# Dilated attention: score-block storage for the third head group and the order of the Vector engine's softmax steps

A Trainium2 kernel in raw Bass, reviewed for correctness before it was run.

## The reference

~~~python
import jax, jax.numpy as jnp
from jax import lax
import numpy as np
D_MODEL = 1024
BATCH = 1
SEQ = 512
DEPTH = 2
N_MIXERS = 2
N_HGRN_LAYERS = (DEPTH + 1) // 2
N_ATTN_LAYERS = DEPTH // 2
HGRN_EXPAND = 128
HGRN_HEADS = D_MODEL // HGRN_EXPAND
HGRN_KEY_DIM = HGRN_EXPAND
HGRN_VAL_DIM = D_MODEL // HGRN_HEADS
HGRN_QK_WIDTH = HGRN_HEADS * HGRN_KEY_DIM
HGRN_V_WIDTH = HGRN_HEADS * HGRN_VAL_DIM
HGRN_IN_WIDTH = 2 * HGRN_QK_WIDTH + 2 * HGRN_V_WIDTH
HGRN_CHUNK = 64
ATTN_HEAD_DIM = 128
DILATED_GROUPS = ((128, 1), (512, 4), (2048, 16))
HEADS_PER_GROUP = 4
N_GROUPS = len(DILATED_GROUPS)
ATTN_HEADS = HEADS_PER_GROUP * N_GROUPS
ATTN_WIDTH = ATTN_HEADS * ATTN_HEAD_DIM
ROPE_THETA = 10000.0
D_FF = ((8 * D_MODEL // 3 + 255) // 256) * 256
NORM_EPS = 1e-6
def rmsnorm(x, gain):
    xf = x.astype(jnp.float32)
    y = xf * lax.rsqrt(jnp.mean(xf * xf, axis=-1, keepdims=True) + NORM_EPS)
    return (y * gain.astype(jnp.float32)).astype(x.dtype)
def rope_tables(seq_len):
    inv_freq = 1.0 / (ROPE_THETA ** (jnp.arange(0, ATTN_HEAD_DIM, 2, dtype=jnp.float32) / ATTN_HEAD_DIM))
    pos = jnp.arange(seq_len, dtype=jnp.float32)
    ang = pos[:, None] * inv_freq[None, :]
    return jnp.cos(ang)[:, None, :], jnp.sin(ang)[:, None, :]
def apply_rope(x, cos, sin):
    xf = x.astype(jnp.float32)
    x1, x2 = jnp.split(xf, 2, axis=-1)
    out = jnp.concatenate([x1 * cos - x2 * sin, x2 * cos + x1 * sin], axis=-1)
    return out.astype(x.dtype)
def hgrn2_mixer(u, w_in, lower_bound, out_gain, w_out):
    B, S, _ = u.shape
    H, K, V, C = HGRN_HEADS, HGRN_KEY_DIM, HGRN_VAL_DIM, HGRN_CHUNK
    proj = u @ w_in
    q, f, i, g = jnp.split(proj, [HGRN_QK_WIDTH, 2 * HGRN_QK_WIDTH, 2 * HGRN_QK_WIDTH + HGRN_V_WIDTH], axis=-1)
    lb = lower_bound.astype(jnp.float32)
    forget = lb + (1.0 - lb) * jax.nn.sigmoid(f.astype(jnp.float32))
    key = 1.0 - forget
    log_f = jnp.log(forget)
    query = jax.nn.silu(q.astype(jnp.float32))
    value = i.astype(jnp.float32)
    def to_chunks(t, d):
        return t.reshape(B, S // C, C, H, d).transpose(1, 0, 3, 2, 4)
    xs = (to_chunks(query, K), to_chunks(key, K), to_chunks(value, V), to_chunks(log_f, K))
    causal = jnp.tril(jnp.ones((C, C), dtype=bool))[:, :, None]
    def chunk_step(state, inp):
        qc, kc, vc, gc = inp
        b = jnp.cumsum(gc, axis=2)
        o_inter = jnp.einsum('bhck,bhkv->bhcv', qc * jnp.exp(b), state)
        diff = b[:, :, :, None, :] - b[:, :, None, :, :]
        decay = jnp.exp(jnp.where(causal, diff, -jnp.inf))
        scores = jnp.einsum('bhtk,bhsk,bhtsk->bhts', qc, kc, decay)
        o_intra = jnp.einsum('bhts,bhsv->bhtv', scores, vc)
        b_last = b[:, :, -1, :]
        k_to_end = kc * jnp.exp(b_last[:, :, None, :] - b)
        new_state = jnp.exp(b_last)[..., None] * state + jnp.einsum('bhck,bhcv->bhkv', k_to_end, vc)
        return new_state, o_inter + o_intra
    state0 = jnp.zeros((B, H, K, V), dtype=jnp.float32)
    _, o = lax.scan(chunk_step, state0, xs)
    o = o.transpose(1, 0, 3, 2, 4).reshape(B, S, H, V)
    o = rmsnorm(o, out_gain)
    o = o * jax.nn.silu(g.astype(jnp.float32)).reshape(B, S, H, V)
    return o.reshape(B, S, H * V).astype(u.dtype) @ w_out
def dilated_window_group(q, k, v, window, dilation):
    B, S, Hg, D = q.shape
    span = window // dilation
    L = S // dilation
    nb = -(-L // span)
    Lp = nb * span
    def to_blocks(t):
        t = t.reshape(B, L, dilation, Hg, D).transpose(0, 2, 3, 1, 4)
        t = jnp.pad(t, ((0, 0), (0, 0), (0, 0), (0, Lp - L), (0, 0)))
        return t.reshape(B, dilation, Hg, nb, span, D)
    qb, kb, vb = to_blocks(q), to_blocks(k), to_blocks(v)
    def with_prev(t):
        prev = jnp.pad(t, ((0, 0), (0, 0), (0, 0), (1, 0), (0, 0), (0, 0)))[:, :, :, :-1]
        return jnp.concatenate([prev, t], axis=4)
    kw, vw = with_prev(kb), with_prev(vb)
    scores = jnp.einsum('bdhnqe,bdhnke->bdhnqk', qb, kw, preferred_element_type=jnp.float32) * (D ** -0.5)
    blk = jnp.arange(nb)[:, None, None] * span
    qpos = blk + jnp.arange(span)[None, :, None]
    kpos = blk - span + jnp.arange(2 * span)[None, None, :]
    mask = (kpos <= qpos) & (kpos >= qpos - span) & (kpos >= 0)
    scores = jnp.where(mask, scores, -jnp.inf)
    m = jnp.max(scores, axis=-1, keepdims=True)
    p = jnp.exp(scores - m)
    l = jnp.sum(p, axis=-1, keepdims=True)
    out = jnp.einsum('bdhnqk,bdhnke->bdhnqe', p, vw.astype(jnp.float32)) / l
    lse = (m + jnp.log(l))[..., 0]
    out = out.reshape(B, dilation, Hg, Lp, D)[:, :, :, :L].transpose(0, 3, 1, 2, 4).reshape(B, S, Hg, D)
    lse = lse.reshape(B, dilation, Hg, Lp)[:, :, :, :L].transpose(0, 3, 1, 2).reshape(B, S, Hg)
    return out, lse
def dilated_attention_mixer(u, w_qkv, w_out, cos, sin):
    B, S, _ = u.shape
    qkv = (u @ w_qkv).reshape(B, S, 3, ATTN_HEADS, ATTN_HEAD_DIM)
    q = apply_rope(qkv[:, :, 0], cos, sin)
    k = apply_rope(qkv[:, :, 1], cos, sin)
    v = qkv[:, :, 2]
    outs, lses = [], []
    for gi, (window, dilation) in enumerate(DILATED_GROUPS):
        hs = slice(gi * HEADS_PER_GROUP, (gi + 1) * HEADS_PER_GROUP)
        o_g, lse_g = dilated_window_group(q[:, :, hs], k[:, :, hs], v[:, :, hs], window, dilation)
        outs.append(o_g)
        lses.append(lse_g)
    o = jnp.stack(outs, axis=2)
    lse = jnp.stack(lses, axis=2)
    alpha = jax.nn.softmax(lse, axis=2)
    o = (o * alpha[..., None]).reshape(B, S, ATTN_WIDTH).astype(u.dtype)
    return o @ w_out
def swiglu_ffn(u, w_in, w_down):
    gate, up = jnp.split(u @ w_in, 2, axis=-1)
    return (jax.nn.silu(gate) * up) @ w_down
def first_inputs(seed: int = 0) -> dict:
    key = jax.random.key(seed)
    ks = jax.random.split(key, 13)
    f32 = jnp.float32
    def dense(k, shape, fan_in):
        return jax.random.normal(k, shape, f32) * (fan_in ** -0.5)
    def gain(k, shape):
        return 1.0 + 0.02 * jax.random.normal(k, shape, f32)
    return {
        "x": jax.random.normal(ks[0], (BATCH, SEQ, D_MODEL), f32),
        "norm_mix": gain(ks[1], (DEPTH, D_MODEL)),
        "norm_ffn": gain(ks[2], (DEPTH, D_MODEL)),
        "hgrn_w_in": dense(ks[3], (N_HGRN_LAYERS, D_MODEL, HGRN_IN_WIDTH), D_MODEL),
        "hgrn_lb_logits": 0.5 * jax.random.normal(ks[4], (DEPTH + 1, HGRN_QK_WIDTH), f32),
        "hgrn_out_norm": gain(ks[5], (N_HGRN_LAYERS, HGRN_VAL_DIM)),
        "hgrn_w_out": dense(ks[6], (N_HGRN_LAYERS, HGRN_V_WIDTH, D_MODEL), HGRN_V_WIDTH),
        "attn_w_qkv": dense(ks[7], (N_ATTN_LAYERS, D_MODEL, 3 * ATTN_WIDTH), D_MODEL),
        "attn_w_out": dense(ks[8], (N_ATTN_LAYERS, ATTN_WIDTH, D_MODEL), ATTN_WIDTH),
        "ffn_w_in": dense(ks[9], (DEPTH, D_MODEL, 2 * D_FF), D_MODEL),
        "ffn_w_down": dense(ks[10], (DEPTH, D_FF, D_MODEL), D_FF),
        "final_norm": gain(ks[11], (D_MODEL,)),
    }
def first_block(x, norm_mix, norm_ffn, hgrn_w_in, hgrn_lb_logits, hgrn_out_norm, hgrn_w_out,
              attn_w_qkv, attn_w_out, ffn_w_in, ffn_w_down, final_norm):
    lb_table = jnp.cumsum(jax.nn.softmax(hgrn_lb_logits.astype(jnp.float32), axis=0), axis=0)
    cos, sin = rope_tables(x.shape[1])
    h = x
    for layer in range(DEPTH):
        u = rmsnorm(h, norm_mix[layer])
        if layer % N_MIXERS == 0:
            a = layer // N_MIXERS
            mix = hgrn2_mixer(u, hgrn_w_in[a], lb_table[layer], hgrn_out_norm[a], hgrn_w_out[a])
        else:
            a = layer // N_MIXERS
            mix = dilated_attention_mixer(u, attn_w_qkv[a], attn_w_out[a], cos, sin)
        h = h + mix
        h = h + swiglu_ffn(rmsnorm(h, norm_ffn[layer]), ffn_w_in[layer], ffn_w_down[layer])
    return rmsnorm(h, final_norm)
DEPTH_2 = 1
D_RNN = D_MODEL
RG_HEADS = 4
RG_BLOCK = D_RNN // RG_HEADS
RG_C = 8.0
CONV4_WIDTH = 4
D_CONV = D_MODEL
CONV3_WIDTH = 3
D_FF_2 = ((8 * D_MODEL + 3 * 256 - 1) // (3 * 256)) * 256
PLE_DIM = 256
EPS = 1e-6
IN_SPLITS = (D_RNN, D_RNN, D_CONV, D_CONV, D_CONV, D_MODEL, D_MODEL)
W_IN = sum(IN_SPLITS)
IN_OFFSETS = tuple(int(v) for v in np.cumsum(IN_SPLITS)[:-1])
def rmsnorm_2(x, g):
    xf = x.astype(jnp.float32)
    y = xf * lax.rsqrt(jnp.mean(xf * xf, axis=-1, keepdims=True) + EPS)
    return (y * g.astype(jnp.float32)).astype(x.dtype)
def causal_depthwise_conv(x, w):
    k_w = w.shape[0]
    t = x.shape[1]
    xp = jnp.pad(x, ((0, 0), (k_w - 1, 0), (0, 0)))
    y = xp[:, 0:t] * w[0]
    for k in range(1, k_w):
        y = y + xp[:, k:k + t] * w[k]
    return y
def block_diag_linear(x, w, b):
    bsz, t, _ = x.shape
    xh = x.reshape(bsz, t, RG_HEADS, RG_BLOCK)
    y = jnp.einsum("bthi,hij->bthj", xh, w) + b
    return y.reshape(bsz, t, RG_HEADS * RG_BLOCK)
def rg_lru(x, w_r, b_r, w_i, b_i, lam):
    r = jax.nn.sigmoid(block_diag_linear(x, w_r, b_r).astype(jnp.float32))
    i = jax.nn.sigmoid(block_diag_linear(x, w_i, b_i).astype(jnp.float32))
    log_a = -RG_C * r * jax.nn.softplus(-lam.astype(jnp.float32))
    a = jnp.exp(log_a)
    mult = jnp.sqrt(-jnp.expm1(2.0 * log_a))
    u = mult * (i * x.astype(jnp.float32))
    def step(h, au):
        a_t, u_t = au
        h = a_t * h + u_t
        return h, h
    h0 = jnp.zeros((x.shape[0], x.shape[2]), jnp.float32)
    _, hs = lax.scan(step, h0, (jnp.swapaxes(a, 0, 1), jnp.swapaxes(u, 0, 1)))
    return jnp.swapaxes(hs, 0, 1).astype(x.dtype)
def hybrid_layer(x, p_i, g_mix, w_in, conv4_w, conv4_b, w_rg_r, b_rg_r, w_rg_i, b_rg_i,
                 lru_lambda, conv3_w, w_out, g_ffn, w_gate_up, w_down, g_ple, w_ple_gate, w_ple):
    h = rmsnorm_2(x, g_mix)
    z = h @ w_in
    rnn_x, rnn_y, conv_b, conv_c, conv_x, gate_rnn, gate_conv = jnp.split(z, IN_OFFSETS, axis=-1)
    rnn_x = causal_depthwise_conv(rnn_x, conv4_w) + conv4_b
    y_rnn = jax.nn.gelu(rnn_y) * rg_lru(rnn_x, w_rg_r, b_rg_r, w_rg_i, b_rg_i, lru_lambda)
    y_conv = conv_b * causal_depthwise_conv(conv_c * conv_x, conv3_w)
    merged = jax.nn.sigmoid(gate_rnn) * y_rnn + jax.nn.sigmoid(gate_conv) * y_conv
    x = x + merged @ w_out
    h = rmsnorm_2(x, g_ffn)
    g, u = jnp.split(h @ w_gate_up, 2, axis=-1)
    x = x + (jax.nn.silu(g) * u) @ w_down
    gate = jax.nn.sigmoid(rmsnorm_2(x, g_ple) @ w_ple_gate)
    x = x + gate * (p_i @ w_ple)
    return x
def second_inputs(seed: int = 0) -> dict:
    key = jax.random.key(seed)
    ks = jax.random.split(key, 20)
    def nrm(k, shape, fan_in):
        return jax.random.normal(k, shape, jnp.float32) * (fan_in ** -0.5)
    def gain(k, shape):
        return 1.0 + 0.05 * jax.random.normal(k, shape, jnp.float32)
    def bias(k, shape):
        return 0.02 * jax.random.normal(k, shape, jnp.float32)
    x = jax.random.normal(ks[0], (BATCH, SEQ, D_MODEL), jnp.float32)
    p = jax.random.normal(ks[1], (DEPTH_2, BATCH, SEQ, PLE_DIM), jnp.float32)
    g_mix = gain(ks[2], (DEPTH_2, D_MODEL))
    w_in = nrm(ks[3], (DEPTH_2, D_MODEL, W_IN), D_MODEL)
    conv4_w = nrm(ks[4], (DEPTH_2, CONV4_WIDTH, D_RNN), CONV4_WIDTH)
    conv4_b = bias(ks[5], (DEPTH_2, D_RNN))
    w_rg_r = nrm(ks[6], (DEPTH_2, RG_HEADS, RG_BLOCK, RG_BLOCK), RG_BLOCK)
    b_rg_r = bias(ks[7], (DEPTH_2, RG_HEADS, RG_BLOCK))
    w_rg_i = nrm(ks[8], (DEPTH_2, RG_HEADS, RG_BLOCK, RG_BLOCK), RG_BLOCK)
    b_rg_i = bias(ks[9], (DEPTH_2, RG_HEADS, RG_BLOCK))
    a_c = jax.random.uniform(ks[10], (DEPTH_2, D_RNN), jnp.float32, minval=0.9, maxval=0.999)
    a0 = a_c ** (1.0 / RG_C)
    lru_lambda = jnp.log(a0) - jnp.log1p(-a0)
    conv3_w = nrm(ks[11], (DEPTH_2, CONV3_WIDTH, D_CONV), CONV3_WIDTH)
    w_out = nrm(ks[12], (DEPTH_2, D_MODEL, D_MODEL), D_MODEL)
    g_ffn = gain(ks[13], (DEPTH_2, D_MODEL))
    w_gate_up = nrm(ks[14], (DEPTH_2, D_MODEL, 2 * D_FF_2), D_MODEL)
    w_down = nrm(ks[15], (DEPTH_2, D_FF_2, D_MODEL), D_FF_2)
    g_ple = gain(ks[16], (DEPTH_2, D_MODEL))
    w_ple_gate = nrm(ks[17], (DEPTH_2, D_MODEL, D_MODEL), D_MODEL)
    w_ple = nrm(ks[18], (DEPTH_2, PLE_DIM, D_MODEL), PLE_DIM)
    g_final = gain(ks[19], (D_MODEL,))
    return {"x": x, "p": p, "g_mix": g_mix, "w_in": w_in, "conv4_w": conv4_w,
            "conv4_b": conv4_b, "w_rg_r": w_rg_r, "b_rg_r": b_rg_r, "w_rg_i": w_rg_i,
            "b_rg_i": b_rg_i, "lru_lambda": lru_lambda, "conv3_w": conv3_w, "w_out": w_out,
            "g_ffn": g_ffn, "w_gate_up": w_gate_up, "w_down": w_down, "g_ple": g_ple,
            "w_ple_gate": w_ple_gate, "w_ple": w_ple, "g_final": g_final}
def second_block(x, p, g_mix, w_in, conv4_w, conv4_b, w_rg_r, b_rg_r, w_rg_i, b_rg_i,
              lru_lambda, conv3_w, w_out, g_ffn, w_gate_up, w_down, g_ple, w_ple_gate,
              w_ple, g_final):
    for i in range(DEPTH_2):
        x = hybrid_layer(x, p[i], g_mix[i], w_in[i], conv4_w[i], conv4_b[i], w_rg_r[i],
                         b_rg_r[i], w_rg_i[i], b_rg_i[i], lru_lambda[i], conv3_w[i], w_out[i],
                         g_ffn[i], w_gate_up[i], w_down[i], g_ple[i], w_ple_gate[i], w_ple[i])
    return rmsnorm_2(x, g_final)
def setup_inputs(seed=0):
    out = dict(first_inputs(seed))
    for name, value in second_inputs(seed + 1).items():
        if name != "x":
            out[name + "_2"] = value
    return out
def reference(
    x, norm_mix, norm_ffn, hgrn_w_in, hgrn_lb_logits, hgrn_out_norm, hgrn_w_out, attn_w_qkv,
    attn_w_out, ffn_w_in, ffn_w_down, final_norm, p_2, g_mix_2, w_in_2, conv4_w_2, conv4_b_2,
    w_rg_r_2, b_rg_r_2, w_rg_i_2, b_rg_i_2, lru_lambda_2, conv3_w_2, w_out_2, g_ffn_2,
    w_gate_up_2, w_down_2, g_ple_2, w_ple_gate_2, w_ple_2, g_final_2,
):
    x = first_block(
        x, norm_mix, norm_ffn, hgrn_w_in, hgrn_lb_logits, hgrn_out_norm, hgrn_w_out, attn_w_qkv,
        attn_w_out, ffn_w_in, ffn_w_down, final_norm,
    )
    return second_block(
        x, p_2, g_mix_2, w_in_2, conv4_w_2, conv4_b_2, w_rg_r_2, b_rg_r_2, w_rg_i_2, b_rg_i_2,
        lru_lambda_2, conv3_w_2, w_out_2, g_ffn_2, w_gate_up_2, w_down_2, g_ple_2, w_ple_gate_2,
        w_ple_2, g_final_2,
    )
_drawn_inputs = setup_inputs
def setup_inputs(seed=0):
    import zlib
    import numpy as np
    out = dict(_drawn_inputs(seed))
    spreads = {}
    factors = {'hgrn_out_norm': 3.08,
     'b_rg_r_2': 61.482,
     'b_rg_i_2': 32.893,
     'g_ple_2': 7.301,
     'norm_ffn': 3.586,
     'attn_w_qkv': 3.229,
     'attn_w_out': 3.226}
    for name, (base, spread) in spreads.items():
        noise = np.random.default_rng([zlib.crc32(name.encode()), seed]).standard_normal(out[name].shape)
        drawn = base * np.exp(spread * noise) if base else spread * noise
        out[name] = __import__('jax').numpy.asarray(drawn.astype(out[name].dtype))
    for name, factor in factors.items():
        out[name] = (out[name] * factor).astype(out[name].dtype)
    return out
~~~

## The kernel before

This version passed the check below.

Parts that the change does not touch are left out, as marked.

~~~python
from contextlib import ExitStack
import itertools
import numpy as np
import concourse.bass as bass
from concourse import mybir
F32 = mybir.dt.float32
F32R = mybir.dt.float32r
U8 = mybir.dt.uint8
ALU = mybir.AluOpType
ACT = mybir.ActivationFunctionType
AX_X = mybir.AxisListType.X
P = 128
S = 512
DM = 1024
KC = DM // P
DFF = 2816
FT = DFF // P
TT = S // P
HG = 8
AH = 12
GH = 4
PLE = 256
PANEL = 2048
HALF = PANEL // KC
LEAST_BLOCK = 16
CUT = 32
LEVELS = (64, 32, 16, 8, 4, 2, 1)
EPS = 1e-6
ATT_SCALE = 128 ** -0.5
MASKED = -1e30
RG_C = 8.0
V_NORM = 0
V_LB = V_NORM + 9 * KC
V_HG = V_LB + 3 * KC
V_C4W = V_HG + 1
V_C4B = V_C4W + 4 * KC
V_BR = V_C4B + KC
V_BI = V_BR + KC
V_LAM = V_BI + KC
V_C3W = V_LAM + KC
V_ALL = V_C3W + 3 * KC
def panel_plan():
    at, first = 0, {}
    for name, n in (("f", 4), ("q", 4), ("i", 4), ("g", 4), ("hgrn_out", 4),
                    ("up0", FT), ("down0", 12),
# ... lines 46 to 48 left out
                    ("up2", FT), ("down2", 12), ("ple", 1), ("gate", 4)):
        first[name] = at
        at += n
    first["end"] = at
    return first
def group_plan():
    at, first = 0, {}
    for name, n in (("f", 4), ("q", 4), ("i", 4), ("g", 4), ("hgrn_out", 4),
                    ("up0", FT), ("down0", 4),
# ... lines 58 to 60 left out
                    ("up2", FT), ("down2", 4), ("ple", 4), ("gate", 4)):
        first[name] = at
        at += n
    return first
SQ0 = [KC * m for m in range(5)] + [KC * (m + 1) for m in range(5, 8)]
GAIN = [V_NORM + KC * m for m in range(5)] + [V_NORM + KC * (m + 1) for m in range(5, 8)]
TWIN = 4
OUT_SPLIT = 6
WARM = 10
def splits_before(m):
    return m - 1 + (m > TWIN)
PAN = panel_plan()
GRP = group_plan()
PAIRS = HG // 2
STEPS = len(LEVELS) + 1
# ... lines 76 to 81 left out
MIX = mixer_order()
HOUT = len(MIX)
SPLIT_HEADS = 5
LEVEL_SLICES = ((3,) * 8, (3,) * 8, (3, 3, 2, 3, 2, 3, 2, 2), (2, 2, 3, 3, 2, 2, 1, 1))
SLICES_BEFORE = [0] + list(itertools.accumulate(n for row in LEVEL_SLICES for n in row))
# ... lines 87 to 112 left out
FIRST_CUTS = (0, 1, 2, 4, 6, KC)
FIRST_PIECES = list(zip(FIRST_CUTS, FIRST_CUTS[1:]))
FAC_LO = 32
def build(nc, wall, x_t, p_t, vecs_d, ident_d, cs_d, lmask_d, amask_d, sel_d, out_t):
    with ExitStack() as ctx:
        UNIT = 4 * S
        def sb(name, shape, dt=F32):
            return ctx.enter_context(nc.sbuf_tensor(name, shape, dt))
        def sem(name):
            return ctx.enter_context(nc.semaphore(name))
# ... lines 123 to 183 left out
        rot = place("rot", "a", 38, [P, 2, S])
        s_ab = [place("s_a", "a", 40, [P, TT, P]), place("s_b", "a", 41, [P, TT, P])]
        av_moved = [place(f"av_moved{n}", *(("un", n - 2) if n // 2 else ("a", 42 + n)), [P, S]) for n in range(TT)]
        pt_a = place("pt_a", "a", 42, [P, TT, P])
# ... lines 188 to 209 left out
        PB = [ctx.enter_context(nc.psum_tensor(f"bank{i}", [P, S], F32)) for i in range(8)]
        MS = PB[4]
# ... lines 212 to 292 left out
        pt_ready = sem("pt_ready")
        blocks_turned = sem("blocks_turned")
        v2_taken = sem("v2_taken")
        v_moved = sem("v_moved")
# ... lines 297 to 325 left out
        xi_ready = sem("xi_ready")
        sgc_ready = sem("sgc_ready")
        gel_ready = sem("gel_ready")
        mg_ready = sem("mg_ready")
        lam_exp = sem("lam_exp")
        lb_exp = sem("lb_exp")
        lb_in = sem("lb_in")
        pf_ready = sem("pf_ready")
        sgate_ready = sem("sgate_ready")
        gate_done = sem("gate_done")
        side_done = sem("side_done")
        gained = sem("gained")
        last_part = sem("last_part")
        rstd_out = sem("rstd_out")
        out_ready = sem("out_ready")
        out_ready_pool = sem("out_ready_pool")
        def wait_apart(eng, s, value):
            eng.wait_ge(s, value)
            eng.sem_inc(waits_apart, 1)
        def vec(first, j):
            return vecs[:, first + j:first + j + 1]
        def vec_i(first, i, step, s):
            return vecs[:, bass.ds(i * step + (first + s), 1)]
        def span_of(l):
            return 1 << (l - 1)
        def decay_at(p, l):
            m = span_of(l)
            if m == 1:
                return forget[:]
            at = 2 * S - 4 * S // m
            return decay[p % 2][:, at:at + 2 * S // m]
        def halves_of(t, l):
            m = span_of(l)
            b = t.rearrange("p (n c) -> p n c", c=2 * m)
            return b[:, :, 0:m], b[:, :, m:2 * m]
        def later_half(t, l):
            m = span_of(l)
            return t.rearrange("p (a n c) -> p a n c", a=2 * TT, c=2 * m)[:, :, :, m:2 * m]
        def level_mask(l):
            m = span_of(l)
            t = lmask[:, LEVELS.index(m), :].rearrange("p (a n c) -> p a n c", a=1, c=2 * m)[:, :, :, m:2 * m]
            return t.to_broadcast([P, 2 * TT, P // (2 * m), m])
        def level_bank(l):
            return PB[5 + l % 2]
        def ends_of(p, l):
            t = decay_at(p, l).rearrange("p (n two) -> p n two", two=2)
            to = [P, S // span_of(l), span_of(l)]
            return t[:, :, 0:1].to_broadcast(to), t[:, :, 1:2].to_broadcast(to)
        def late_head(p, l):
            if l == 4 and p:
                return 2 * p - 2
            if l == 0 and p > 1:
                return 2 * p - 3
        def tail_bank(hd):
            return PB[5] if hd == HG - 1 else PB[7]
        def root_bank(hd):
            return PB[6] if hd == HG - 1 else MS
        def key_bank(hd):
            return PB[hd - 1] if hd >= HG - 2 else tail_bank(hd)
        def root_of(hd):
            return rstd if hd == HG - 1 else rstd2
        def keys_turned(hd):
            t = decay[0][:, 0:3 * P].rearrange("p (c d) -> p c d", d=P)
            return t if hd == HG - 1 else k_endt
        def states_of(hd):
            t = decay[0][:, S:S + 3 * P].rearrange("p (c d) -> p c d", d=P)
            return t if hd == HG - 1 else state
        def score_bank(hd):
            return PB[5] if hd < GH else PB[5 + hd % 2]
        def turn_bank(hd):
            return PB[7] if hd < GH or hd % 2 == 0 else MS
        def weigh_bank(hd):
            return PB[7] if hd < GH else PB[(4, 5, 6, 7, 2, 3, 2, 3)[hd - GH]]
        def factor_bank(hd):
            return PB[(5, 6, 7, 4)[hd % 4]]
        def scores_of(hd):
            return s_ab[0 if hd < GH else hd % 2]
        def turned_scores(hd):
            return pt_a[:] if hd < GH else aqk[:, AH + hd, :].rearrange("p (n c) -> p n c", c=P)
        def row_bank(g):
            t = PB[5 + g][0:GH, :]
            return by_residue(t, g) if g else in_order(t)
        def in_order(t, g=1):
            if g == 2:
                return t.rearrange("p (a b r) -> p a b r", b=TT, r=TT)
            return t.rearrange("p (a r) -> p a r", r=TT)
        def lrow(g):
            return ssq[0:GH, :] if g == 2 else sq[0:GH, g, :]
        def by_four(t):
            return t.rearrange("p (a r) -> p r a", r=TT)
        def by_residue(t, g=1):
            if g == 2:
                return t.rearrange("p (r b a) -> p a b r", r=TT, b=TT)
            return t.rearrange("p (r a) -> p a r", r=TT)
        def blocks_of(hd):
            return s_ab[hd % 2][:].rearrange("p n c -> p (n c)")[:, 0:TT * CUT]
        def by_tile(t):
            return t.rearrange("p (r a) -> p r a", r=TT)
        def qk_banks(g, t):
            return (PB[6], PB[7]) if (g, t) == (0, 2) else (PB[0], PB[1]) if (g, t) == (0, 3) else pair(GRP[f"a{g}"] + t)
        def rg_banks(q):
            return [PB[n] for n in ((4, 5), (6, 7), (0, 1), (2, 3))[q]]
        def tokens(t):
            return slice(t * S // 2, (t + 1) * S // 2)
        def part_bank(t, c):
            return PB[5 + c] if t else pair(GRP["gate"] + 3)[c]
        def sum_bank(t):
            return PB[7] if t else MS
        def ple_banks(q):
            return (PB[5], PB[6]) if q == 2 else pair(GRP["ple"] + q)
        def rx_banks(t):
            return [PB[n] for n in ((0, 1), (2, 3), (6, 7), (4, 5))[t]]
        block = ctx.enter_context(nc.Block())
        @block.sync
        def _(sp):
            def load_panels(a, b):
                n = (b - a) // 2
                with sp.Fori(0, n) as i:
                    for s in range(2):
                        sp.wait_ge(lo_ready, i * 2 + (a + s - 1))
                        sp.dma_start(raw[:, (a + s) % 2, :], wall[i * 2 + (a + s)]).then_inc(raw_loaded[(a + s) % 2], 16)
                if (b - a) % 2:
                    sp.wait_ge(lo_ready, b - 2)
                    sp.dma_start(raw[:, (b - 1) % 2, :], wall[b - 1]).then_inc(raw_loaded[(b - 1) % 2], 16)
            x_v = x_t.rearrange("(k p) s -> p k s", p=P)
            def first_weights(n):
                a, b = FIRST_PIECES[n]
                for p in range(2):
                    sp.dma_start(first_raw[p][:, a * HALF:b * HALF], wall[MIX[p]][:, a * HALF:b * HALF])\
                        .then_inc(first_loaded[p][n], 16)
            sp.dma_start(h[:, 0, :], x_v[:, 0, :]).then_inc(x0_loaded, 16)
            first_weights(0)
            sp.dma_start(h[:, 1, :], x_v[:, 1, :]).then_inc(x_loaded[0], 16)
            first_weights(1)
            for j in range(1, KC // 2):
                sp.dma_start(h[:, 2 * j:2 * j + 2, :], x_v[:, 2 * j:2 * j + 2, :]).then_inc(x_loaded[j], 16)
                first_weights(j + 1)
            for n in range(2, 4):
                sp.dma_start(raw[:, n % 2, :], wall[MIX[n]]).then_inc(raw_loaded[n % 2], 16)
            sp.dma_start(ident[:], ident_d).then_inc(const_loaded, 16)
            sp.dma_start(amask[:], amask_d).then_inc(const_loaded, 16)
            sp.dma_start(lmask_f[:], lmask_d).then_inc(const_loaded, 16)
            sp.wait_ge(consts_ready, 2)
            for a in (0, FAC_LO):
                sp.dma_start(sel[a:a + GH, :, :], sel_d).then_inc(const_loaded, 16)
            for n in range(4, HOUT):
                sp.wait_ge(lo_ready, n - 1)
                sp.dma_start(raw[:, n % 2, :], wall[MIX[n]]).then_inc(raw_loaded[n % 2], 16)
            load_panels(HOUT, PAN["a0"] + 2)
            sp.wait_ge(panel_done, PAN["a0"])
            sp.dma_start(cs[:], cs_d).then_inc(cs_loaded, 16)
            load_panels(PAN["a0"] + 2, PAN["attn_out"] + 2)
            sp.wait_ge(pv_done, GH)
            sp.wait_ge(qk_ready, 12)
            for n in range(TT):
                sp.wait_ge(v2_taken, n + 1)
                for b in range(TT if n < TT - 1 else 2):
                    sp.dma_start(av_moved[n][CUT * b:CUT * (b + 1), :], av[b::TT, 2, n, :])                        .then_inc(v_moved if n < TT - 1 else last_v_moved, 16)
            load_panels(PAN["attn_out"] + 2, PAN["down2"] + 4)
            sp.wait_ge(act_ready, 3 * FT)
            sp.dma_start(un[:], p_t.rearrange("(k p) s -> p k s", p=P)).then_inc(p_loaded, 16)
            load_panels(PAN["down2"] + 4, PAN["ple"])
            for p in range(PAN["ple"], PAN["end"]):
                at = PAN["end"] - 1 if p == PAN["ple"] else p - 1
                sp.wait_ge(lo_ready, p - 1)
                sp.dma_start(raw[:, p % 2, :], wall[at]).then_inc(raw_loaded[p % 2], 16)
            out_v = out_t.rearrange("(k p) s -> p k s", p=P)
            stores = ((0, 0, 2), (0, 2, 4), (0, 6, 8), (0, 4, 6), (1, 0, 2), (1, 2, 4), (1, 6, 8), (1, 4, 6))
            for t, a, b in stores:
                if a < OUT_SPLIT:
                    sp.wait_ge(out_ready, OUT_SPLIT * t + b)
                else:
                    sp.wait_ge(out_ready_pool, (KC - OUT_SPLIT) * (t + 1))
                sp.dma_start(out_v[:, a:b, tokens(t)], h[:, a:b, tokens(t)]).then_inc(out_stored, 16)
            sp.wait_ge(out_stored, 16 * len(stores))
        @block.gpsimd
        def _(pool):
            def lo(p, s, i=None):
                q = p if i is None else i * 2 + p
                pool.wait_ge(hi_ready, q + 1)
                for k in range(PANEL // S):
                    c = slice(k * S, (k + 1) * S)
                    ins = nc.gpsimd.tensor_tensor(w_lo[:, s, c], raw[:, s, c], w_hi[:, s, c].bitcast(F32),
                                                  ALU.subtract)
                ins.then_inc(lo_ready, 1)
            def lo_panels(a, b):
                n = (b - a) // 2
                with pool.Fori(0, n) as i:
                    for s in range(2):
                        lo(a + s, (a + s) % 2, i)
                if (b - a) % 2:
# ... lines 517 to 610 left out
        def _(act):
# ... lines 612 to 665 left out
            def column_scale():
                act.wait_ge(columns_done, 1)
                bank = PB[5][:, 0:2 * TT * CUT].rearrange("p (k c) -> p k c", c=CUT)
                af(rcol[:], bank[:, :, 0], ACT.Copy).then_inc(columns_scaled, 1)
                act.wait_ge(columns_scaled, 1)
# ... lines 671 to 818 left out
            def exps(hd):
                act.wait_ge(max_ready, hd + 1)
                r = 4 * (hd % 2)
                for n in range(TT):
                    s_n = scores_of(hd)[:, n, :] if hd < 2 * GH else blocks_of(hd)[:, n * CUT:(n + 1) * CUT]
                    ins = af(s_n, s_n, ACT.Exp, bias=cols[:, r + 1, n:n + 1], scale=ATT_SCALE,
                             accum_out=lst[:, hd, n:n + 1])
                    if hd < GH and n:
                        ins = af(s_ab[1][:, n, :], s_ab[1][:, n, :], ACT.Exp, bias=cols[:, r + 1, n:n + 1],
                                 scale=ATT_SCALE, accum_out=cols[:, r + 3, n:n + 1])
                ins.then_inc(p_ready, 1)
            def turned(hd):
                act.wait_ge(pt_done, hd + 1)
                if hd < GH:
# ... lines 833 to 841 left out
            def values(g, c):
# ... lines 843 to 850 left out
                if g == 2:
                    ins.then_inc(v2_taken, 1)
                    if c % 2:
                        act.wait_ge(v2_taken, c + 1)
                        act.sem_inc(group_free, 1)
                        if c == TT - 1:
                            for b in range(2, TT):
                                act.dma_start(av_moved[c][CUT * b:CUT * (b + 1), :], av[b::TT, 2, c, :])                                    .then_inc(last_v_moved, 16)
                elif c % 2:
                    ins.then_inc(group_free, 1)
# ... lines 861 to 884 left out
            for g in (1, 2):
                for t in range(4):
                    p, hd = PAN[f"a{g}"] + t, 4 * (g - 1) + t
                    act.wait_ge(panel_done, p + 1)
                    if hd:
                        turned(hd - 1)
                    halves(g, t)
                    conv(p + 2)
                    exps(hd)
            conv(PAN["v1"] + 2)
            turned(7)
            exps(8)
            exps(9)
# ... lines 898 to 1060 left out
        def _(dve):
# ... lines 1062 to 1246 left out
            def last_lower(hd):
                dve.wait_ge(ohi_made, hd - (HG - 2) + 1)
                tt(o_lo[:, hd, :], root_bank(hd)[:], o_hi[:, hd, :].bitcast(F32), ALU.subtract).then_inc(oh_ready, 1)
            def tail(p, hd, step):
                if step == 1:
                    chunk_states(hd)
                elif step == (2 if p < PAIRS - 1 else 3):
                    head_taken(hd)
            forget_in(0)
            query_in(0)
            forgets(0)
            keys(0)
            first_decay(0)
            dve.wait_ge(lam_exp, 1)
            ch.link(ts(spl[:, 2, :], spl[:, 1, :], 2.0, None, ALU.add))
            ch.link(nc.vector.reciprocal(spl[:, 3, :], spl[:, 2, :]))
            ch.link(tt(spl[:, 1, :], spl[:, 1, :], spl[:, 3, :], ALU.mult))
            ch.link(tt(spl[:, 2, :], spl[:, 1, :], spl[:, 1, :], ALU.mult))
            ch.link(ts(spl[:, 3, :], spl[:, 2, :], 1.0 / 19, 1.0 / 17, ALU.mult, ALU.add))
            for k in (15, 13, 11, 9, 7, 5, 3, 1):
                ch.link(tt(spl[:, 3, :], spl[:, 3, :], spl[:, 2, :], ALU.mult))
                ch.link(ts(spl[:, 3, :], spl[:, 3, :], 1.0 / k, None, ALU.add))
            ch.link(tt(spl[:, 3, :], spl[:, 3, :], spl[:, 1, :], ALU.mult))
            ch.link(stt(spl[:, 0, :], spl[:, 3, :], 2.0, spl[:, 0, :], ALU.mult, ALU.add))
            ch.link(ts(spl[:, 0, :], spl[:, 0, :], RG_C, None, ALU.mult))
            ts(spl[:, 4, :], spl[:, 0, :], -1.0, None, ALU.mult)
            ts(spl[:, 5, :], spl[:, 0, :], -2.0, None, ALU.mult)
            dve.wait_ge(const_loaded, 80)
            cp(lmask[:], lmask_f[:]).then_inc(masks_ready, 1)
            dve.wait_ge(masks_ready, 1)
            for e in range(2):
                ins = nc.vector.memset(scores_of_pair[e][:], 0.0)
            ch.step(ins)
            cp(sel_r[:], sel[:]).then_inc(sel_ready, 1)
            ch.settle()
            for p in range(PAIRS):
                for l in range(STEPS):
                    if l == 0:
                        take_products(p, 0)
                        take_products(p, 1)
                    else:
                        fold_queries(p, l)
                        take_level(p, l)
                    if p:
                        tail(p, 2 * p - 2 + l // 4, l % 4)
                        if l == (1 if p < PAIRS - 1 else 2):
                            gate_in(p - 1)
                        if p == PAIRS - 1 and l == 6:
                            gate_in(p)
                    if l == 5 and p:
                        head_normed(2 * p - 2)
                    if l == 1 and p > 1:
                        head_normed(2 * p - 3)
                    if p < PAIRS - 1:
                        if l == 2:
                            forget_in(p + 1)
                        elif l == 3:
                            forgets(p + 1)
                        elif l == 5:
                            keys(p + 1)
                            query_in(p + 1)
                        elif l == 7:
                            first_decay(p + 1)
            chunk_states(HG - 2)
            chunk_states(HG - 1)
            head_normed(HG - 3)
            head_taken(HG - 2)
            head_taken(HG - 1)
            last_made(HG - 2)
            last_made(HG - 1)
            last_lower(HG - 2)
            last_lower(HG - 1)
            residual(PAN["hgrn_out"], GRP["hgrn_out"], 1, 0, 1)
            ffn(0, 1, 1)
            def rotate(g, t):
                for c in range(2):
                    j = (t // 2) * AH + GH * g + 2 * (t % 2) + c
                    dve.wait_ge(rot_ready, 2 * (4 * g + t) + c + 1)
                    bank = qk_banks(g, t)[c][:]
                    ch.step(tt(bank, bank, cs[:, 0, :], ALU.mult))
                    ch.link(tt(rot[:, c, :], rot[:, c, :], cs[:, 1, :], ALU.mult))
                    if g:
                        ins = tt(by_tile(aqk[:, j, :]), by_four(bank), by_four(rot[:, c, :]), ALU.add)
                    else:
                        ins = tt(aqk[:, j, :], bank, rot[:, c, :], ALU.add)
                ins.then_inc(qk_ready, 1)
                dve.wait_ge(qk_ready, 4 * g + t + 1)
                dve.sem_inc(group_free, 1)
            def spread(k, n=TT):
                return amask[:, k:k + 1, :].to_broadcast([P, n, P])
            def maxima(hd):
                r = 4 * (hd % 2)
                s_h = scores_of(hd)[:]
                dve.wait_ge(s_done, hd + 1)
                bank = score_bank(hd)[:].rearrange("p (n c) -> p n c", c=P)
                if hd >= 2 * GH + 2:
                    dve.wait_ge(blocks_turned, hd - 2 * GH - 1)
                if hd >= 2 * GH:
                    ch.settle()
                    s_h = blocks_of(hd).rearrange("p (n c) -> p n c", c=CUT)
                    bank = score_bank(hd)[:, 0:TT * CUT].rearrange("p (n c) -> p n c", c=CUT)
                    mask = amask[:, 2:3, 0:CUT].to_broadcast([P, TT, CUT])
                else:
                    mask = spread(0)
                ch.step(tt(s_h, bank, mask, ALU.add))
                if hd < GH:
                    prev = PB[6][:, P:S].rearrange("p (n c) -> p n c", c=P)
                    ch.step(tt(s_ab[1][:, 1:TT, :], prev, spread(1, TT - 1), ALU.add))
                ch.settle()
                ch.step(nc.vector.tensor_reduce(mst[:, hd, :], s_h, AX_X, ALU.max))
                if hd < GH:
                    ch.link(nc.vector.tensor_reduce(cols[:, r + 3, 1:TT], s_ab[1][:, 1:TT, :], AX_X, ALU.max))
                    ch.step(tt(mst[:, hd, 1:TT], mst[:, hd, 1:TT], cols[:, r + 3, 1:TT], ALU.max))
                ch.settle()
                ts(cols[:, r + 1, :], mst[:, hd, :], -ATT_SCALE, None, ALU.mult).then_inc(max_ready, 1)
            def head_sums(hd):
                r = 4 * (hd % 2)
                dve.wait_ge(p_ready, hd + 1)
                if hd < GH:
                    ch.step(tt(lst[:, hd, 1:TT], lst[:, hd, 1:TT], cols[:, r + 3, 1:TT], ALU.add))
            def attended(hd):
                dve.wait_ge(pv_done, hd + 1)
                g = hd // GH
                if g == 0:
                    cp(o_raw[:, hd, :], weigh_bank(hd)[:]).then_inc(oraw_ready, 1)
                else:
                    cp(in_order(o_raw[:, hd, :], g), by_residue(weigh_bank(hd)[:], g)).then_inc(oraw_ready, 1)
            def cleared(hd):
                ch.step(nc.vector.memset(turned_scores(hd), 0.0))
            def turned(hd):
                dve.wait_ge(p_ready, hd + 1)
                ch.settle()
                for b in range(TT):
                    rows = slice(CUT * b, CUT * (b + 1))
                    ins = nc.vector.transpose(turned_scores(hd)[rows, :, rows], blocks_of(hd)[rows, :])
                ins.then_inc(blocks_turned, 1)
            dve.wait_ge(cs_loaded, 16)
            dve.wait_ge(rstd_ready, 3)
            for a in range(2):
                ins = tt(cs[:, a, :], cs[:, a, :], rstd[:], ALU.mult)
            ch.link(ins)
            for t in range(4):
                rotate(0, t)
            for g in (1, 2):
                for t in range(4):
                    hd = 4 * (g - 1) + t
                    rotate(g, t)
                    if hd:
                        head_sums(hd - 1)
                    maxima(hd)
                    if 0 < hd <= GH:
                        attended(hd - 1)
            nc.vector.memset(fac[:].bitcast(F32), 0.0).then_inc(fac_zeroed, 1)
            head_sums(7)
            for b in range(TT):
                rows = slice(CUT * b, CUT * (b + 1))
                ins = cp(amask[rows, 2, 0:CUT], amask[rows, 0, rows])
            ch.step(ins)
            maxima(8)
            maxima(9)
            cleared(8)
            head_sums(8)
            turned(8)
            maxima(10)
            cleared(9)
            head_sums(9)
            turned(9)
            maxima(11)
            cleared(10)
            cleared(11)
            dve.wait_ge(mrows_done, 1)
            ch.link(cp(trow[:], PB[5][0:GH, :]))
            for g in (1, 2):
                ch.link(tt(in_order(trow[:], g), in_order(trow[:], g), row_bank(g), ALU.max))
            for g in range(3):
                ins = tt(in_order(erow[:, g, :], g), row_bank(g), in_order(trow[:], g), ALU.subtract)
            ins.then_inc(row_diff, 1)
            head_sums(10)
            head_sums(11)
            ch.settle()
            dve.sem_inc(sums_ready, 1)
            turned(10)
            turned(11)
            dve.wait_ge(row_exp, 1)
            dve.wait_ge(lrows_done, 1)
            for g in range(3):
                tt(in_order(lrow(g), g), row_bank(g), in_order(erow[:, g, :], g), ALU.mult).then_inc(lrow_ready, 1)
            dve.wait_ge(lrow_ready, 3)
            ch.link(tt(trow[:], lrow(0), lrow(1), ALU.add))
            ch.link(tt(trow[:], trow[:], lrow(2), ALU.add))
            ch.link(nc.vector.reciprocal(trow[:], trow[:]))
            for g in range(3):
                tt(erow[:, g, :], erow[:, g, :], trow[:], ALU.mult).then_inc(fac_made, 1)
            for hd in (6, 7):
                attended(hd)
            for g in range(3):
                dve.wait_ge(fac_upper, g + 1)
                tt(fac[FAC_LO:FAC_LO + GH, g, :], erow[:, g, :], fac[0:GH, g, :].bitcast(F32), ALU.subtract)\
                    .then_inc(fac_ready, 1)
            def weighted(hd):
                dve.wait_ge(fac_done, hd + 1)
                dve.wait_ge(oraw_ready, hd + 1)
                bank = factor_bank(hd)[:]
                tt(bank, o_raw[:, hd, :], bank, ALU.mult).then_inc(prod_ready, 1)
            for first in (0, 6):
                weighted(first)
                for hd in range(first, first + 6):
                    if hd + 1 < first + 6:
                        weighted(hd + 1)
                    dve.wait_ge(aohi_ready, hd + 1)
                    tt(ao_lo[:, hd, :], factor_bank(hd)[:], ao_hi[:, hd, :].bitcast(F32), ALU.subtract)\
                        .then_inc(ao_ready, 1)
            residual(PAN["attn_out"], GRP["attn_out"], 2, 2, 3)
            ffn(1, 3, 3)
            dve.wait_ge(r4_ready, 1)
            ch.link(tt(sq[:, 0, :], rstd2[:], rstd2[:], ALU.mult))
            tt(sq[:, 0, :], sq[:, 0, :], PB[5][:], ALU.mult).then_inc(t5_ready, 1)
            dve.wait_ge(r5_ready, 1)
            ch.link(tt(rstd[:], rstd[:], rstd2[:], ALU.mult))
            dve.sem_inc(rstd_ready, 1)
            def rx_scale(t):
                dve.wait_ge(panel_done, PAN["rx"] + t + 1)
                for c in range(2):
                    b = rx_banks(t)[c][:]
                    tt(b, b, rstd[:], ALU.mult).then_inc(rx_scaled, 1)
            def rx_taps(t):
                dve.wait_ge(rx_scaled, 2 * t + 2)
                dve.wait_ge(rx_tapped, 2 * t + 2)
                for tap in range(3):
                    d = 3 - tap
                    for c in range(2):
                        j = 2 * t + c
                        x = x4[:, j, d:S]
                        ins = stt(x, rx_banks(t)[c][:, 0:S - d], vec(V_C4W + tap * KC, j), x, ALU.mult, ALU.add)
                        if tap == 2:
                            ins.then_inc(x4_made, 1)
                        else:
                            ch.step(ins)
                    if tap < 2:
                        ch.settle()
                dve.wait_ge(x4_made, 2 * t + 2)
                if t < 2:
                    dve.sem_inc(group_free, 1 if t else 3)
            def x4_lower(t):
                for j in (2 * t, 2 * t + 1):
                    dve.wait_ge(x4_upper, j + 1)
                    tt(x4_lo[:, j, :], x4[:, j, :], x4_hi[:, j, :].bitcast(F32), ALU.subtract).then_inc(x4_ready, 1)
            for t in range(4):
                rx_scale(t)
                if t:
                    x4_lower(t - 1)
                rx_taps(t)
            ch.link(tt(ssq2[:], rstd[:], rstd[:], ALU.mult))
            x4_lower(3)
            for j in range(KC):
                s, g = j % 2, GRP["cx"] + j
                b, w = pair(g)[0], V_C3W + j
                dve.wait_ge(panel_done, PAN["cx"] + j + 1)
                ch.step(tt(sq[:, s, :], pair(g)[1][:], ssq2[:], ALU.mult))
                stt(h[:, j, :], h[:, j, :], vec(GAIN[TWIN], j), rstd2[:], ALU.mult, ALU.mult).then_inc(h_ready, 1)
                ch.settle()
                ch.link(tt(b[:], b[:], sq[:, s, :], ALU.mult))
                ch.link(ts(cc[:, j, :], b[:], vec(w + 2 * KC, 0), None, ALU.mult))
                ch.link(stt(cc[:, j, 2:S], b[:, 0:S - 2], vec(w, 0), cc[:, j, 2:S], ALU.mult, ALU.add))
# ... lines 1511 to 1612 left out
        def _(pe):
            def mm(out, lhsT, rhs, start=True, stop=True):
                return nc.tensor.matmul(out, lhsT, rhs, start=start, stop=stop, skip_group_check=True)
            def at(c, i, step):
                return c if i is None else i * step + c
            def panel(p, g, x_hi, x_lo, i=None, pstep=2, gstep=2, ks=tuple(range(KC)), first=True, last=True,
# ... lines 1619 to 1621 left out
                w = [t[:, s, :].rearrange("p (k c) -> p k c", c=HALF) for t in (w_hi, w_lo)]
                pe.wait_ge(hi_ready, at(p + 1, i, pstep))
                if first and free:
                    pe.wait_ge(*free)
                elif first:
                    pe.wait_ge(group_free, at(g + 1, i, gstep))
                if late:
                    ks, last_k, last = ks[:-1], ks[-1], False
# ... lines 1630 to 1641 left out
                if beside is not None:
                    beside(nk)
                pe.wait_ge(lo_ready, at(p + 1, i, pstep))
                for c in range(2):
                    for n, k in enumerate(ks):
# ... lines 1647 to 1730 left out
            def token_columns():
                pe.wait_ge(rstd_ready, 3)
                for k in range(2 * TT):
                    tile_of = (near, far)[k // TT]
                    ins = nc.tensor.transpose(PB[5][:, k * CUT:(k + 1) * CUT], tile_of(rstd[0:CUT, :], k % TT),
                                              ident[0:CUT, 0:CUT])
                ins.then_inc(columns_done, 1)
            def last_sum(t):
# ... lines 1739 to 1800 left out
            def level(p, l, a):
# ... lines 1802 to 1815 left out
                for c in range(TT * a, TT * a + TT):
                    if l == 0:
                        for b in range(P // CUT):
                            at = slice(CUT * b, CUT * (b + 1))
                            ins = mm(near(PB[5 + a], c - TT * a)[at, at], near(key[p % 2], c)[:, at], near(q, c)[:, at])
                    elif span_of(l) >= LEAST_BLOCK:
                        for b in range(P // (2 * span_of(l))):
                            ins = early_late(near(level_bank(l), c // 2), near(key[p % 2], c), near(q, c),
                                             span_of(l), b, (c % 2) * P // 2)
                    else:
                        for b in range(P // CUT):
                            at, to = slice(CUT * b, CUT * (b + 1)), c * P // 2 + b * CUT // 2
                            ins = mm(level_bank(l)[at, to:to + CUT // 2], near(key[p % 2], c)[:, at],
                                     halves_of(near(q, c)[:, at], l)[1])
                ins.then_inc(lev_done, 1)
            def keys_by_token(hd):
# ... lines 1832 to 1913 left out
            def score(hd):
# ... lines 1915 to 1920 left out
                for n in range(TT):
                    if hd >= 2 * GH:
                        for b in range(TT):
                            ins = mm(score_bank(hd)[CUT * b:CUT * (b + 1), CUT * n:CUT * (n + 1)], near(q, n)[:, b::TT],
                                     near(k, n)[:, b::TT])
                        continue
# ... lines 1927 to 1930 left out
            def turn(hd):
# ... lines 1932 to 1936 left out
                for n in range(TT):
                    ins = nc.tensor.transpose(near(turn_bank(hd), n), scores_of(hd)[:, n, :], ident[:])
                    if hd < GH and n:
                        ins = nc.tensor.transpose(near(MS, n), s_ab[1][:, n, :], ident[:])
                ins.then_inc(pt_done, 1)
            def weigh(hd):
# ... lines 1943 to 1947 left out
                else:
                    pe.wait_ge(blocks_turned, hd - 2 * GH + 1)
                    pe.wait_ge(v_moved, 16 * TT * (TT - 1))
                for n in range(TT):
# ... lines 1952 to 2153 left out
def kernel(**inputs):
# ... lines 2155 to 2164 left out
    args = [nc.dram_tensor(k, a.shape, mybir.dt.from_np(a.dtype), kind="ExternalInput").ap()
            for k, a in arrays.items()]
    out = nc.dram_tensor("out_t", (DM, S), F32, kind="ExternalOutput").ap()
# ... lines 2168 to 2171 left out
~~~

## The change

The Vector engine should take the row maxima of the last two heads without first waiting for the exponentials and block transposes of heads 8 and 9. Each of heads 8 to 11 therefore gets its own 128-column block in `s_ab`, so heads 10 and 11 no longer reuse the blocks of 8 and 9, and the `blocks_turned` wait inside `maxima` goes away. The sums and turns of heads 8 and 9 move behind `maxima(11)`. The first head's maxima also move ahead of the rotation of group 1's first panel, so the Scalar engine can start `exps(0)` sooner.

~~~diff
--- before.py
+++ after.py
@@ -417,9 +417,10 @@
             if g == 2:
                 return t.rearrange("p (r b a) -> p a b r", r=TT, b=TT)
             return t.rearrange("p (r a) -> p a r", r=TT)
         def blocks_of(hd):
-            return s_ab[hd % 2][:].rearrange("p n c -> p (n c)")[:, 0:TT * CUT]
+            at = hd // 2 % 2 * TT * CUT
+            return s_ab[hd % 2][:].rearrange("p n c -> p (n c)")[:, at:at + TT * CUT]
         def by_tile(t):
             return t.rearrange("p (r a) -> p r a", r=TT)
         def qk_banks(g, t):
             return (PB[6], PB[7]) if (g, t) == (0, 2) else (PB[0], PB[1]) if (g, t) == (0, 3) else pair(GRP[f"a{g}"] + t)
@@ -1338,10 +1339,8 @@
                 r = 4 * (hd % 2)
                 s_h = scores_of(hd)[:]
                 dve.wait_ge(s_done, hd + 1)
                 bank = score_bank(hd)[:].rearrange("p (n c) -> p n c", c=P)
-                if hd >= 2 * GH + 2:
-                    dve.wait_ge(blocks_turned, hd - 2 * GH - 1)
                 if hd >= 2 * GH:
                     ch.settle()
                     s_h = blocks_of(hd).rearrange("p (n c) -> p n c", c=CUT)
                     bank = score_bank(hd)[:, 0:TT * CUT].rearrange("p (n c) -> p n c", c=CUT)
@@ -1389,12 +1388,14 @@
                 rotate(0, t)
             for g in (1, 2):
                 for t in range(4):
                     hd = 4 * (g - 1) + t
-                    rotate(g, t)
                     if hd:
+                        rotate(g, t)
                         head_sums(hd - 1)
                     maxima(hd)
+                    if hd == 0:
+                        rotate(g, t)
                     if 0 < hd <= GH:
                         attended(hd - 1)
             nc.vector.memset(fac[:].bitcast(F32), 0.0).then_inc(fac_zeroed, 1)
             head_sums(7)
@@ -1404,15 +1405,14 @@
             ch.step(ins)
             maxima(8)
             maxima(9)
             cleared(8)
-            head_sums(8)
-            turned(8)
+            cleared(9)
             maxima(10)
-            cleared(9)
-            head_sums(9)
-            turned(9)
             maxima(11)
+            for hd in (8, 9):
+                head_sums(hd)
+                turned(hd)
             cleared(10)
             cleared(11)
             dve.wait_ge(mrows_done, 1)
             ch.link(cp(trow[:], PB[5][0:GH, :]))
~~~

## The check

The check is the build for the chip, then a run in the instruction-level simulator with its race detector on. The run must end, and the outputs must be finite and agree with the reference within bounds. The ways it can end:

A. it passes
B. a data race: two accesses to the same memory (SBUF, PSUM or DRAM) that nothing orders, a PSUM bank conflict among them
C. a semaphore race: a wait that different increments can meet, or an increment or clear that is not ordered with a wait and can change what the wait sees
D. deadlock or hang: instructions wait on each other for ever, whether the build finds the cycle, the simulator stops, or the run times out
E. NaN or inf turns up in an output or on the way
F. wrong values: finite, but they differ from the reference by more than the check allows
G. a read of memory that was never written or still holds another tile's data, or an access out of bounds
H. the build refuses the kernel: no space, an operand or instruction that the hardware rules do not allow, or a check of the builder such as low-precision accumulation
I. the chip stops the program with an error

## The review, before the run

**Score blocks (`s_ab`).** `at = hd // 2 % 2 * TT * CUT` gives 0 for heads 8 and 9, and 128 for heads 10 and 11. With `s_ab[hd % 2]` this makes four disjoint blocks inside 512 columns. `maxima(10)` writes `s_ab[0][128:256]` while `exps(8)` and `turned(8)` use `s_ab[0][0:128]`. The removed `dve.wait_ge(blocks_turned, ...)` is no longer needed for these bytes. Older readers of the full tiles, `turn(6)` and `turn(7)`, should precede the later scores on TensorE, so `s_done` still covers them.

**Bias columns (`cols`): least trust.** `maxima` still uses `r = 4 * (hd % 2)`, so heads 8 and 10 share row 1, and heads 9 and 11 share row 5.
- Writer: `ts(cols[:, r + 1, :], mst[:, hd, :], -ATT_SCALE, ...)` on VectorE.
- Reader: `exps(hd)` on ScalarE, four activations with `bias=cols[:, r + 1, n:n + 1]`.

In the old order, `head_sums(8)` and `turned(8)` waited for `p_ready >= 9` before `maxima(10)`. That wait also kept row 1 intact until `exps(8)` had finished. `head_sums(9)` did the same for row 5 before `maxima(11)`.

In the new order, the last `p_ready` wait before `maxima(10)` is `head_sums(7)`, value 8. That covers `exps(7)` only. `exps(8)` starts at `max_ready >= 9`, and on its own queue it follows `conv(PAN["v1"] + 2)` and `turned(7)`. Meanwhile VectorE runs `maxima(9)`, two memsets and `maxima(10)`.

The one cross-engine wait left in `maxima(10)` is `s_done >= 11`. `score_bank(10)` is `PB[5]`, as for head 8, so TensorE must learn that `maxima(8)` has read the bank. `max_ready` is enough for that and says nothing of `exps(8)`. Only a hidden TensorE wait on ScalarE work after `exps(8)`, such as a `group_free` from `values(1, ...)` ahead of `score(10)`, would close the gap. The reordering gains most when score 10 is ready early, which argues against such a wait.

If the write lands first, `exps(8)` uses head 10's maximum while `mst[:, 8]` keeps its own, so head 8's softmax weight would also be wrong. As the Trainium skill's "Trainium Architecture — The Big Picture" says, engines synchronise only through semaphores, so an ordering that merely happens in time is no protection.

**`cleared(9)` moved up.** It zeroes `aqk[:, AH + 9, :]`, head 9's keys. `maxima(9)` has already waited for `s_done >= 10`, so `score(9)` has read them. The `ch.settle()` in `maxima(10)` and in `turned` orders the memsets before the transposes.

**Semaphore counts.** `max_ready` still reaches 12 and `blocks_turned` still reaches 4, both in head order. `head_sums` keeps its `p_ready` waits. For heads from 4 up it does nothing else, so moving it loses no arithmetic.

**`maxima(0)` before `rotate(1, 0)`.** Head 0 needs queries and keys from group 0, all rotated earlier. `rotate(1, 0)` still waits for `rot_ready >= 9`, so its `group_free` increment stays behind the ScalarE ones that precede it. `rot` and `aqk` have no overlap with `s_ab` or `cols`. ScalarE runs `halves(1, 0)` before `exps(0)`, so no cycle shows. A deadlock would need `score(0)` to wait for a fifth rotation.

**Deadlock at the tail.** `turned(8)` now follows `maxima(11)`, so TensorE must not place `weigh(8)` before `score(11)`. `weigh(8)` also needs group 2's values moved by DMA, so an early place is unlikely.

**PSUM and numerics.** `mrows` can now start before `exps(8)` ends, but banks 5 and 6 are freed by the maxima. Bank 7's `turned(6)` read precedes `exps(7)`, which `p_ready >= 8` covers. Shapes, dtypes and alignment are unchanged, and the new block columns are written before they are read.

Chances: A 0.25, B 0.63, C 0.02, D 0.05, E 0.005, F 0.03, G 0.005, H 0.005, I 0.005.

Forecast: B

## The result

The version failed with a data race.

~~~text
RaceCondition: Single-core race (core 0)
WRITE(cols) without proper synchronization with prior op READ(cols) which is Activation instruction #332, but this WRITE is only synchronized with Activation instructions through #329.
Prior Instruction I-1249 : ACT Activation wait:S[max_ready]>=9 out=[dt.float32@s_a_82_set:[[512, 128], [1, 32]], dt.float32@lst_set+32:[[48, 128], [1, 1]]] in=[dt.float32@s_a_82_set:[[512, 128], [1, 32]], dt.float32@cols_set+4:[[32, 128], [1, 1]], 0.08838834764831845, 0] func=ActivationFunctionType.Exp 
Current Instruction I-3066 : DVE TensorScalarPtr wait:S[dve_chain]>=196 out=[dt.float32@cols_set+4:[[32, 128], [1, 4]]] in=[dt.float32@mst_set+40:[[48, 128], [1, 4]], -0.08838834764831845] op0=AluOpType.mult reverse0=False op1=AluOpType.bypass reverse1=False apply_transpose=False is_tensor_scalar_addr=False is_scalar_tensor_tensor=False is_tensor_tensor_scan=False negate_second_output=False  update:S[max_ready]++1
~~~

## The repair

A later version passed the same check. Against the failing version:

~~~diff
--- before.py
+++ after.py
@@ -1401,23 +1401,23 @@
             head_sums(7)
             for b in range(TT):
                 rows = slice(CUT * b, CUT * (b + 1))
                 ins = cp(amask[rows, 2, 0:CUT], amask[rows, 0, rows])
             ch.step(ins)
             maxima(8)
             maxima(9)
             cleared(8)
             cleared(9)
-            maxima(10)
-            maxima(11)
             for hd in (8, 9):
                 head_sums(hd)
                 turned(hd)
+            maxima(10)
+            maxima(11)
             cleared(10)
             cleared(11)
             dve.wait_ge(mrows_done, 1)
             ch.link(cp(trow[:], PB[5][0:GH, :]))
             for g in (1, 2):
                 ch.link(tt(in_order(trow[:], g), in_order(trow[:], g), row_bank(g), ALU.max))
             for g in range(3):
                 ins = tt(in_order(erow[:, g, :], g), row_bank(g), in_order(trow[:], g), ALU.subtract)
             ins.then_inc(row_diff, 1)
~~~

## Which parts matter

Each of these was run through the same check:

- only the part of the repair at lines 1410 to 1411 (from `maxima(10)`) of the failing version: failed with a data race ("RaceCondition: Single-core race (core 0) / WRITE(aqk_75) without proper synchronization with prior op READ(aqk_75) which is PE instruction #4457, but this WRITE is only synchronized with PE instructions through #4420. / Prior Instruction I-7910 :  PE Matmult wait:S[max_ready]>=9 out=[dt.float32@bank5_set:[[512, 32], [1, 32]]] in=[dt.float32@aqk_75_set+11264:[[12288, 128], [4, 32]], dt.float32@aqk_75_set+5120:[[12288, 128], [4, 32]]] start_tensor_calc=True stop_tensor_calc=True tile_size=(128, 32) tile_position=(0, 0) ")
- only the part of the repair at lines 1415 to 1415 (from `cleared(10)`) of the failing version: failed with a data race, as before

## Why

**The fault.** Heads 8 and 10 share one row of `cols`, and the new order lets VectorE rewrite that row while ScalarE may still be reading it.

In `maxima`, `r = 4 * (hd % 2)` is 0 for heads 8 and 10 and 4 for heads 9 and 11. The last statement, `ts(cols[:, r + 1, :], mst[:, hd, :], -ATT_SCALE, None, ALU.mult)`, therefore writes row 1 for both even heads. `exps(hd)` reads that row as `bias=cols[:, r + 1, n:n + 1]`. The change gave each of heads 8 to 11 its own block in `s_ab`, but left these rows shared.

**The operands in the message agree.** Each head has four values in `mst`, `lst` and a `cols` row.
- The writer reads `mst_set+40`, and 40 / 4 = 10, so it belongs to `maxima(10)`. It writes `cols_set+4`, which is row 1.
- The reader accumulates into `lst_set+32`, and 32 / 4 = 8, so it belongs to `exps(8)` with n = 0. It reads the same `cols_set+4`.

**The order of events.** `maxima(8)` raises `max_ready` to 9, which allows `exps(8)`. VectorE goes on through `maxima(9)`, two memsets and `maxima(10)`. Its last shown wait on ScalarE's exponentials is `head_sums(7)`, which is `p_ready >= 8` and covers nothing after `exps(7)`.

The wait on `s_done` in `maxima(10)` does not help. The partial run that deletes the early maxima prints a matmul of `score(10)`: its operands at `aqk` offsets 5120 and 11264 are rows 10 and 22 of 512. The wait printed on it is `S[max_ready]>=9`, which says that `maxima(8)` has finished and nothing about `exps(8)`. Any other waits of `score` are in lines left out above, but the checker finds the write ordered only through Activation instruction #329, short of #332.

In the passing version, `head_sums(8)` and `turned(8)` stood before `maxima(10)`. Each waits for `p_ready >= 9`. Those waits guarded the bias row as well as the sums and the turn.

**The repair.** It moves `maxima(10)` and `maxima(11)` behind the loop that calls `head_sums` and `turned` for heads 8 and 9. VectorE then sees `p_ready >= 9` and `>= 10` before either row is rewritten. `p_ready` is raised by the last activation of each `exps`, so this is a real cure.

The cost is the intended overlap: the last two maxima follow the exponentials and turns of heads 8 and 9, and `maxima(10)` now follows head 9's too, which it did not before the change.

**The partial runs.** The two halves are one move.
- Deleting the early calls alone leaves `cleared(10)` without the `s_done` wait inside `maxima(10)`, so it races with the read of head 10's keys.
- Adding the late calls alone leaves the early write in place, and a data race remains.

**Lines that needed no mending.** The split in `blocks_of`, the dropped `blocks_turned` wait, the earlier `cleared(9)` and `maxima(0)` ahead of `rotate` all stay in the repaired version, which passes.

**Not settled.** The evidence does not say which line issues #329. `maxima(11)` against `exps(9)` on row 5 has the same shape, but no run reports it. Giving heads 10 and 11 rows of their own in `cols` might keep the early order; not run.

## On a chip

Yes, it could do harm: if `maxima(10)` writes first, `exps(8)` uses head 10's maximum as its bias while `mst` keeps head 8's own, so head 8's share of the combined output is scaled wrongly. This rests on the code and on the Trainium skill's "Trainium Architecture — The Big Picture", which says engines run in parallel and are ordered only by semaphores. Nothing shown tells how often the write would win on a chip.

## The review in hindsight

The review forecast B and named the buffer, the two heads and both instructions. The deciding step was to ask what the moved calls had been guarding besides their own data: "That wait also kept row 1 intact until `exps(8)` had finished." It then counted the wait left in the new order: "the last `p_ready` wait before `maxima(10)` is `head_sums(7)`, value 8."

It left one way out open, a TensorE wait ahead of `score(10)` that would imply `exps(8)` had finished. The lines it needed are left out above, so the doubt was fair. The race message closes it, since the checker finds the write ordered with Activation instructions only through #329. The partial run agrees: the wait printed on that matmul is `max_ready` at 9, the semaphore the review had called enough for the bank and silent on `exps(8)`. It also saw the same exposure for row 5, which no run reported. There is no real flaw in the deciding argument.

## What to carry to other kernels

When a buffer is split so that a wait can go or steps can be reordered, list every other buffer that the same wait was protecting, small per-head scratch rows included. Check each index that still repeats, such as `hd % 2`, against the new distance between its writer and its last reader on the other engine. A call moved for its arithmetic also moves the semaphore waits inside it: here both `head_sums` and `maxima` carried waits that later writes relied on.
